# A change to a kernel

A Trainium2 kernel in Tile. Each change is traced through the code before it is run; then its result is given, and at the end why.

## The inputs

From the reference program:

~~~python
D_MODEL = 1024
BATCH = 1
SEQ = 1024
DEPTH = 1
DEC_BATCH = 8
DEC_SEQ = 8
PAST_LEN = 2048
PAGE_SIZE = 128
N_Q_HEADS = 8
N_KV_HEADS = 2
GROUP = N_Q_HEADS // N_KV_HEADS
HEAD_DIM = 64
WINDOW = 128
N_BUCKETS = 32
MAX_DISTANCE = 128
ATTN_WIDTH = N_Q_HEADS * HEAD_DIM
KV_WIDTH = N_KV_HEADS * HEAD_DIM
HG_HEADS = 4
HG_KDIM = 128
HG_VDIM = 128
HG_WIDTH = HG_HEADS * HG_KDIM
HG_VWIDTH = HG_HEADS * HG_VDIM
HG_CHUNK = 64
D_FF = 2816
EPS = 1e-6
F_TINY = 1e-30
SPLIT_SIZES = (ATTN_WIDTH, KV_WIDTH, KV_WIDTH, HG_WIDTH, HG_WIDTH, HG_VWIDTH, HG_VWIDTH, D_MODEL, D_MODEL)
IN_WIDTH = sum(SPLIT_SIZES)
kernel_name = "hybrid_swa_sink_hgrn2_macaron_step"
_first_inputs = setup_inputs
~~~

The reference program's inputs, by name, type and shape:

~~~text
x_prompt: float32 [1, 1024, 1024]
x_sample: float32 [8, 8, 1024]
cache_win_k: float32 [1, 8, 128, 2, 64]
cache_win_v: float32 [1, 8, 128, 2, 64]
state_hgrn: float32 [1, 8, 4, 128, 128]
ffn1_norm: float32 [1, 1024]
ffn1_w1: float32 [1, 1024, 2816]
ffn1_w3: float32 [1, 1024, 2816]
ffn1_w2: float32 [1, 2816, 1024]
mix_norm: float32 [1, 1024]
w_in: float32 [1, 1024, 4864]
q_norm: float32 [1, 64]
k_norm: float32 [1, 64]
sinks: float32 [1, 8]
rel_bias_table: float32 [32, 8]
hgrn_lb_logits: float32 [2, 512]
hg_norm: float32 [1, 128]
w_up_attn: float32 [1, 512, 1024]
w_up_hgrn: float32 [1, 512, 1024]
w_out: float32 [1, 1024, 1024]
ffn2_norm: float32 [1, 1024]
ffn2_w1: float32 [1, 1024, 2816]
ffn2_w3: float32 [1, 1024, 2816]
ffn2_w2: float32 [1, 2816, 1024]
~~~

## The kernel

This version passes the check below. Parts that the changes do not touch are left out, as marked.

~~~python
from contextlib import ExitStack
import concourse.bass as bass
import concourse.tile as tile
from concourse import mybir
from concourse.masks import make_identity
F32 = mybir.dt.float32
F32R = mybir.dt.float32r
AF = mybir.ActivationFunctionType
ALU = mybir.AluOpType
AX = mybir.AxisListType
P = 128
D = 1024
KC = D // P
NP = 1024
NS = 64
NT = NP + NS
DFF = 2816
NF = DFF // P
EPS = 1e-6
HQ = 8
HD = 64
HH = 4
SCALE = HD ** -0.5
NEG = -3.0e38
F_TINY = 1e-30
SB = 6
GATES_A = range(13)
FA, FB, FH = 3.8, 3.8, 3.8
TK = 2
NS_, NL = 0.8, 1.2
U8 = mybir.dt.uint8
RANGES = ((0, 384), (384, 384), (768, 320))
class Layer:
    def __init__(self, tc, ctx, io):
        self.tc, self.nc, self.io = tc, tc.nc, io
        nc = self.nc
        self.cp = ctx.enter_context(tc.tile_pool(name="cp", bufs=1))
        self.pg = ctx.enter_context(tc.tile_pool(name="pg", bufs=1))
        self.ps = ctx.enter_context(tc.tile_pool(name="ps", bufs=8, space=bass.MemoryType.PSUM))
        self.n = 0
        self.clk = 0.0
        self.debt = 0.0
        self.later = []
        self.todo = []
        self.weng = nc.gpsimd
        self.pre = None
        cp = self.cp
        self.ident = cp.tile([P, P], F32, name="ident")
        make_identity(nc, self.ident)
        self.ones = cp.tile([P, P], F32, name="ones")
        nc.vector.memset(self.ones, 1.0)
    def t(self, tag, shape, dt=F32, bufs=None, name=None):
        self.n += 1
        return self.pg.tile(shape, dt, tag=tag, bufs=bufs, name=f"{name or tag}_{self.n}")
    def psum(self, shape=(P, 512)):
        self.n += 1
        return self.ps.tile(list(shape), F32, tag="ps", name=f"ps_{self.n}")
    def page(self, tag, dt=F32):
        bufs = {"h": 8, "p": 6}[tag]
        return self.t(tag, [P, NT], dt, bufs)
    def u_tiles(self, r):
        n = RANGES[r][1]
        return tuple(self.t(f"u{r}", [P, KC, n], F32R, 2) for _ in range(2))
    def us(self, r):
        self.force(("n", r))
        return [(self.u[r][0][:, k, :], self.u[r][1][:, k, :]) for k in range(KC)]
    def split(self, hi, lo, src, eng=None):
        nc = self.nc
        nc.scalar.copy(out=hi, in_=src)
        (eng or nc.vector).tensor_tensor(out=lo, in0=src, in1=hi.bitcast(F32), op=ALU.subtract)
    def weight(self, src, tag, nb):
        nc = self.nc
        shape = [P] + list(src.shape[1:])
        raw = self.t("raw", shape, F32, 2)
        nc.sync.dma_start(out=raw, in_=src)
        hi = self.t(tag, shape, F32R, nb, name=tag + "h")
        lo = self.t(tag, shape, F32R, nb, name=tag + "l")
        self.split(hi, lo, raw, self.weng)
        return hi, lo
    def defer(self, us, fn, key=None):
        self.later.append((self.clk + us, self.n, fn, key))
        self.n += 1
    def tick(self):
        while self.later:
            d = min(self.later, key=lambda x: x[:2])
            if d[0] > self.clk:
                return
            self.later.remove(d)
            d[2]()
    def force(self, key=None):
        while True:
            ds = [x for x in self.later if key is None or x[3] == key]
            if not ds:
                return
            d = min(ds, key=lambda x: x[:2])
            self.later.remove(d)
            d[2]()
    def fill(self, us):
        self.debt += us
        while self.todo and self.debt > 1.9:
            start = self.clk
            self.todo.pop(0)()
            self.debt -= self.clk - start
    def need(self, unit):
        while unit in self.todo:
            self.todo.pop(0)()
    def mm3(self, out, pairs):
        nc = self.nc
        n = len(pairs)
        for i, ((wh, wl), (uh, ul)) in enumerate(pairs):
            nc.tensor.matmul(out, lhsT=wh, rhs=uh, start=(i == 0), stop=False)
            nc.tensor.matmul(out, lhsT=wh, rhs=ul, start=False, stop=False)
            nc.tensor.matmul(out, lhsT=wl, rhs=uh, start=False, stop=(i == n - 1))
            self.clk += 3 * out.shape[-1] / 2400
            if i % TK == TK - 1 or i == n - 1:
                self.tick()
    def rstd(self, ss, shape, inv_n, tag):
        nc = self.nc
        if shape[1] > 64:
            v, r = (self.t("s", [P, 384], F32, SB, name=tag + x)[:shape[0], :shape[1]] for x in "vr")
        else:
            v, r = (self.t(tag + x, [P, shape[1]], F32, 2)[:shape[0]] for x in "vr")
        nc.vector.tensor_scalar(out=v, in0=ss, scalar1=inv_n, scalar2=EPS, op0=ALU.mult, op1=ALU.add)
        nc.scalar.activation(out=r, in_=v, func=AF.Sqrt)
        nc.vector.reciprocal(out=r, in_=r)
        nc.vector.tensor_tensor(out=v, in0=v, in1=r, op=ALU.mult)
        nc.vector.tensor_tensor(out=v, in0=v, in1=r, op=ALU.mult)
        nc.vector.tensor_scalar(out=v, in0=v, scalar1=-0.5, scalar2=1.5, op0=ALU.mult, op1=ALU.add)
        nc.vector.tensor_tensor(out=r, in0=r, in1=v, op=ALU.mult)
        return r
    def load_x(self, weights):
        nc, io = self.nc, self.io
        self.u = [self.u_tiles(r) for r in range(3)]
        self.xp = io["x_prompt"].rearrange("a t d -> (a t) d")
        self.xs = io["x_sample"].rearrange("b t d -> (b t) d")
        grow = self.t("p", [1, D], F32, 6, name="grow")
        nc.scalar.dma_start(out=grow, in_=io["ffn1_norm"])
        gb = self.t("p", [P, D], F32, 6, name="gb")
        for j in range(2):
            pg = self.psum()
            nc.tensor.matmul(pg, lhsT=self.ones[0:1, :], rhs=grow[:, j * 512:(j + 1) * 512], start=True, stop=True)
            nc.vector.tensor_copy(out=gb[:, j * 512:(j + 1) * 512], in_=pg)
        self.h = [self.page("h") for _ in range(KC)]
        warm = self.t("ss", [P, 3], F32, 3)
        nc.scalar.activation(out=warm, in_=self.ones[:, 0:3], func=AF.Sqrt)
        due = iter((2.0, 2.0, 6.0, 10.0, 10.0, 14.0))
        for r in range(3):
            ss = self.t("ss", [P, 3], F32, 3)
            if r == 2:
                nc.vector.memset(ss, 1.0)
            xs = []
            for j in range(3):
                i = r * 3 + j
                m = P if i < 8 else NS
                x = self.t("wb", [P, D], F32, 6, name="x")
                nc.sync.dma_start(out=x[:m], in_=self.xp[i * P:(i + 1) * P, :] if i < 8 else self.xs)
                jk = self.t("p", [P, D], F32, 6, name="jk")
                nc.scalar.activation(out=jk[:m], in_=x[:m], func=AF.Square, accum_out=ss[:m, j:j + 1])
                (nc.gpsimd if r or j == 1 else nc.vector).tensor_tensor(out=jk[:m], in0=x[:m], in1=gb[:m], op=ALU.mult)
                xs.append((jk, m, x))
            rr = self.rstd(ss, [P, 3], 1.0 / D, "x")
            if r == 0:
# ... lines 163 to 171 left out
    def load_part(self, r, j, x, m, rr):
# ... lines 173 to 176 left out
        for half in range(2):
            pu = self.psum((P, 4, P))
            for c in range(4):
                k = half * 4 + c
                nc.tensor.transpose(pu[:, c, :m], x[:m, k * P:(k + 1) * P], self.ident[:m, :m])
            ks = slice(half * 4, half * 4 + 4)
            (nc.vector.tensor_copy if half else nc.scalar.copy)(out=uh[:, ks, c0:c0 + m], in_=pu[:, :, :m])
            nc.vector.tensor_tensor(out=ul[:, ks, c0:c0 + m], in0=pu[:, :, :m], in1=uh[:, ks, c0:c0 + m].bitcast(F32), op=ALU.subtract)
    def load_h(self):
        nc = self.nc
        def load(i):
            m = P if i < 8 else NS
            x = self.t("wb", [P, D], F32, 6, name="x")
            nc.sync.dma_start(out=x[:m], in_=self.xp[i * P:(i + 1) * P, :] if i < 8 else self.xs)
            for half in range(2):
                self.defer(6.0 + 2 * half, lambda half=half: self.h_part(i, x, half), "h")
        for i in range(3, 9):
            self.defer(4.0 * i, lambda i=i: load(i), "h")
    def h_part(self, i, x, half):
        nc = self.nc
        m = P if i < 8 else NS
        ph = self.psum((P, 4, P))
        for c in range(4):
            k = half * 4 + c
            nc.tensor.transpose(ph[:, c, :m], x[:m, k * P:(k + 1) * P], self.ident[:m, :m])
        for c in range(4):
            k = half * 4 + c
            (nc.scalar.copy if c % 2 else nc.vector.tensor_copy)(out=self.h[k][:, i * P:i * P + m], in_=ph[:, c, :m])
    def norm_square(self, g, r, k, fresh=False):
# ... lines 206 to 214 left out
        def sums():
            for b, o in enumerate(offs):
                nc.tensor.matmul(pss[:, b:b + 1], lhsT=sq[:, o:o + P], rhs=self.ones[:, 0:1], start=(k == 0 and b == 0), stop=(k == KC - 1), skip_group_check=True)
        def root():
            rr = self.rstd(pss[:, :3], [P, 3], 1.0 / D, "n")
            dg = self.t("s", [P, 384], F32, SB, name="dg")
            for b, o in enumerate(offs):
                nc.vector.tensor_scalar(out=dg[:, b * P:(b + 1) * P], in0=self.ident, scalar1=rr[:, b:b + 1], scalar2=None, op0=ALU.mult)
            self.defer(4.5, lambda: apply(dg), key)
        def apply(dg):
            pr = self.psum()
            for b, o in enumerate(offs):
                nc.tensor.matmul(pr[:, o:o + P], lhsT=self.ones, rhs=dg[:, b * P:(b + 1) * P], start=True, stop=True, skip_group_check=True)
            rb = self.t("s", [P, 384], F32, SB, name="rb")[:, :n]
            nc.scalar.copy(out=rb, in_=pr[:, :n])
# ... lines 230 to 232 left out
            def high(k):
                w = self.t("s", [P, 384], F32, SB, name="w")[:, :n]
                (nc.vector if k % 3 == 0 else nc.gpsimd).tensor_tensor(out=w, in0=self.h[k][:, r0:r0 + n], in1=rb, op=ALU.mult)
                nc.scalar.activation(out=uh[:, k, :], in_=w, func=AF.Copy, scale=g[:, k:k + 1])
                self.defer(NL, lambda: low(k, w), key)
            def low(k, w):
                nc.vector.scalar_tensor_tensor(out=ul[:, k, :], in0=w, scalar=g[:, k:k + 1], in1=uh[:, k, :].bitcast(F32), op0=ALU.mult, op1=ALU.subtract)
# ... lines 240 to 244 left out
    def w13(self, w1, w3, f):
        return [self.weight(w.rearrange("a (k p) f -> p (a k) f", p=P)[:, :, f * P:(f + 1) * P], "wa", 6) for w in (w1, w3)]
    def ffn(self, w1, w3, w2_, after_chunk=None, after_first=None):
        nc = self.nc
        def stage_a(f):
# ... lines 250 to 252 left out
            for r, (r0, n) in enumerate(RANGES):
                sl = slice(r0, r0 + n)
                pa, pb = self.psum(), self.psum()
                us = self.us(r)
# ... lines 257 to 264 left out
    def two_stage(self, nf, stage_a, w2, scale, after_chunk, after_first=None):
        nc = self.nc
        w2 = w2.rearrange("a (k p) d -> p (a k) d", p=P)
        G = 2
        def stage_b(fs, ps, last):
            self.force("h")
            w = [self.weight(w2[:, f, :].rearrange("p (k d) -> p k d", k=KC), "wb", 6) for f in fs]
            for r, (r0, n) in enumerate(RANGES):
                sl = slice(r0, r0 + n)
                for k in range(KC):
                    po = self.psum()
                    self.mm3(po[:, :n], [((w[i][0][:, k], w[i][1][:, k]), (ps[i][0][:, sl], ps[i][1][:, sl])) for i in range(len(fs))])
                    nc.vector.scalar_tensor_tensor(out=self.h[k][:, sl], in0=po[:, :n], scalar=scale, in1=self.h[k][:, sl], op0=ALU.mult, op1=ALU.add)
                    if last:
                        after_chunk(r, k)
        pend = []
        for f in range(nf):
            pend.append((f, stage_a(f)))
            if f == 0 and after_first:
                after_first()
            if len(pend) == G + 1:
                stage_b([x[0] for x in pend[:G]], [x[1] for x in pend[:G]], False)
                pend = pend[G:]
        while pend:
            now, pend = pend[:G], pend[G:]
            stage_b([x[0] for x in now], [x[1] for x in now], not pend)
# ... lines 291 to 295 left out
        def part(half):
            for j, c0 in enumerate(range(r0, r0 + n, P)):
                m = min(P, r0 + n - c0)
                y = self.t("p", [P, 512], F32, 6, name="y")
                pt = self.psum((P, 4, P))
                for c in range(4):
                    nc.tensor.transpose(pt[:m, c, :], self.h[half * 4 + c][:, c0:c0 + m], self.ident)
                (nc.scalar.copy if (j + half) % 2 else nc.vector.tensor_copy)(out=y[:m], in_=pt[:m].rearrange("p a b -> p (a b)"))
                nc.sync.dma_start(out=(yp[c0:c0 + m, :] if c0 < NP else ys)[:, half * 512:(half + 1) * 512], in_=y[:m])
        if k % 4 == 3:
            self.defer(1.5, lambda: part(k // 4))
    def column(self, name, n):
        c = self.cp.tile([P, n], F32, name="c_" + name)
        with self.nc.allow_non_contiguous_dma(reason="gains"):
            self.nc.scalar.dma_start(out=c, in_=self.io[name].rearrange("a (k p) -> p (a k)", p=P))
        return c
    def make_bias_rows(self):
        nc, io = self.nc, self.io
        tb = self.cp.tile([32, HQ], F32, name="tb")
# ... lines 315 to 323 left out
        for h in range(HQ):
            pr = self.psum()
            nc.tensor.matmul(pr[:, :384], lhsT=lt[:, h, :], rhs=oh, start=True, stop=True)
            r = self.t("s", [P, 384], F32, SB)
            nc.any.tensor_copy(out=r, in_=pr[:, :384])
            nc.sync.dma_start(out=rv[:, h, :], in_=r)
    def small_consts(self):
        nc, io, cp = self.nc, self.io, self.cp
        self.sink_b = cp.tile([P, HQ], F32, name="sink_b")
        nc.scalar.dma_start(out=self.sink_b, in_=io["sinks"].to_broadcast([P, HQ]))
        self.kn_b = cp.tile([P, HD], F32, name="kn_b")
        nc.scalar.dma_start(out=self.kn_b, in_=io["k_norm"].to_broadcast([P, HD]))
        self.qn = cp.tile([P, 1], F32, name="qn")
        self.hg = cp.tile([P, 1], F32, name="hg")
        with nc.allow_non_contiguous_dma(reason="gains"):
            for j in range(2):
                nc.scalar.dma_start(out=self.qn[j * HD:(j + 1) * HD, :], in_=io["q_norm"].rearrange("a d -> d a"))
            nc.scalar.dma_start(out=self.hg, in_=io["hg_norm"].rearrange("a d -> d a"))
        self.bones2 = cp.tile([P, 2], F32, name="bones2")
        nc.scalar.dma_start(out=self.bones2, in_=io["c_bones2"])
        self.sink_s = cp.tile([P, 2], F32, name="sink_s")
# ... lines 345 to 351 left out
        lg = cp.tile([P, 2, HH], F32, name="lg")
# ... lines 353 to 355 left out
        self.lb = cp.tile([P, HH], F32, name="lb")
        self.omlb = cp.tile([P, HH], F32, name="omlb")
        mx = cp.tile([P, HH], F32, name="lbmx")
# ... lines 359 to 366 left out
    def proj_units(self, load, evac):
        w = []
        def unit(r):
            if not w:
                w.extend(load())
            r0, n = RANGES[r]
            pa = self.psum()
            self.mm3(pa[:, :n], [((w[0][:, k], w[1][:, k]), u) for k, u in enumerate(self.us(r))])
            evac(pa[:, :n], r0, n)
        return [lambda r=r: unit(r) for r in range(3)]
    def w_in(self, c0):
        return self.weight(self.win[:, :, c0:c0 + P], "wa", 6)
    def proj_tok_units(self, c0, evac):
        ws = []
        def unit(i):
            if not ws:
                ws.extend(self.weight(self.win[:, 4 * j:4 * j + 4, c0:c0 + 256], "wa", 6) for j in range(2))
            m = P if i < 8 else NS
            sl = slice(i % 3 * P, i % 3 * P + m)
            pa = self.psum()
            self.mm3(pa[:m, :256], [((u[0][:, sl], u[1][:, sl]), (ws[k // 4][0][:, k % 4], ws[k // 4][1][:, k % 4])) for k, u in enumerate(self.us(i // 3))])
            evac(i, pa[:m, :256], m)
        return [lambda i=i: unit(i) for i in range(9)]
    def keys_values(self):
        nc, io = self.nc, self.io
        self.kT = self.page("h")
        self.v = self.t("wb", [P, 8, P], F32, 6, name="v")
        kna = self.t("wb", [P, 8, P], F32, 6, name="kna")
        def evac(i, pa, m):
            ss = self.t("kss", [P, 2], F32, 2)
            for kv in range(2):
                jk = self.t("s", [P, 384], F32, SB, name="jk")
                nc.scalar.activation(out=jk[:m, :HD], in_=pa[:, kv * HD:(kv + 1) * HD], func=AF.Square, accum_out=ss[:m, kv:kv + 1])
            r = self.rstd(ss[:m], [m, 2], 1.0 / HD, "k")
            kn = kna[:, i, :] if i < 8 else self.t("s", [P, 384], F32, SB, name="kn")
            for kv in range(2):
                nc.vector.scalar_tensor_tensor(out=kn[:m, kv * HD:(kv + 1) * HD], in0=pa[:, kv * HD:(kv + 1) * HD], scalar=r[:, kv:kv + 1], in1=self.kn_b[:m], op0=ALU.mult, op1=ALU.mult)
            vt = self.v[:, i, :] if i < 8 else self.v_s
            nc.scalar.copy(out=vt, in_=pa[:, P:2 * P])
# ... lines 406 to 411 left out
            def back():
                pt = self.psum()
                nc.tensor.transpose(pt[:, :m], kn[:m, :P], self.ident[:m, :m])
                nc.scalar.copy(out=self.kT[:, i * P:i * P + m], in_=pt[:, :m])
            self.defer(6.0, back, "k")
        for unit in self.proj_tok_units(512, evac):
            unit()
        for name in ("k", "v"):
            nc.scalar.dma_start(
# ... lines 421 to 423 left out
    def queries(self):
# ... lines 425 to 427 left out
        for c in range(4):
            def load(c=c):
                raw = self.t("raw", [P, KC, 2, HD], F32, 2)
                for j in range(2):
                    nc.sync.dma_start(out=raw[:, :, j, :], in_=self.win[:, :, j * 256 + c * HD:j * 256 + (c + 1) * HD])
                hi = self.t("wa", [P, KC, P], F32R, 6, name="wah")
                lo = self.t("wa", [P, KC, P], F32R, 6, name="wal")
                self.split(hi, lo, raw.rearrange("p k a b -> p k (a b)"))
                return hi, lo
            def evac(pa, r0, n, c=c):
                sq = self.t("s", [P, 384], F32, SB, name="sqq")
                nc.scalar.activation(out=sq[:, :n], in_=pa, func=AF.Square)
                nc.vector.tensor_scalar(out=self.q[c][:, r0:r0 + n], in0=pa, scalar1=self.qn, scalar2=None, op0=ALU.mult)
                nb = n // P
                def sums():
                    pss = self.psum()
                    for b in range(nb):
                        nc.tensor.matmul(pss[:, 2 * b:2 * b + 2], lhsT=sq[:, b * P:(b + 1) * P], rhs=self.bones2, start=True, stop=True)
                    nc.vector.tensor_copy(out=ssq[:, r0 // P:r0 // P + nb, :, c], in_=pss[:, :2 * nb].rearrange("p (b k) -> p b k", k=2))
                    if n % P:
                        pb = self.psum()
                        nc.tensor.matmul(pb[:, :NS], lhsT=self.bones128, rhs=sq[:, nb * P:n], start=True, stop=True)
                        nc.vector.tensor_copy(out=sss[:, c, :], in_=pb[:, :NS])
                self.defer(2.0, sums, "q")
            for unit in self.proj_units(load, evac):
                unit()
        self.fill(3.0)
        self.force("q")
        self.force("k")
        self.rs = self.rstd(ssq.rearrange("p b k c -> p (b k c)"), [P, 64], 1.0 / HD, "q")
        nc.vector.tensor_scalar(out=self.rs, in0=self.rs, scalar1=SCALE, scalar2=None, op0=ALU.mult)
        rss = self.rstd(sss.rearrange("p c n -> p (c n)"), [P, 4 * NS], 1.0 / HD, "s")
        for c in range(4):
            nc.vector.scalar_tensor_tensor(
                out=self.qs[:, :, c, :], in0=self.q[c][:, NP:].rearrange("p (b t) -> p b t", t=8), scalar=SCALE,
                in1=rss[:, c * NS:(c + 1) * NS].rearrange("p (b t) -> p b t", t=8), op0=ALU.mult, op1=ALU.mult)
    def softmax(self, st, sink, g, tag):
        nc = self.nc
        mx = self.t(tag + "mx", [P, g], F32, 6)
        nm = self.t(tag + "nm", [P, g], F32, 6)
        es = self.t(tag + "es", [P, g], F32, 6)
        den = self.t(tag + "dn", [P, g], F32, 6)
        nc.vector.tensor_reduce(out=mx, in_=st, axis=AX.X, op=ALU.max)
        nc.vector.tensor_tensor(out=mx, in0=mx, in1=sink, op=ALU.max)
        nc.vector.tensor_scalar(out=nm, in0=mx, scalar1=-1.0, scalar2=None, op0=ALU.mult)
        nc.vector.tensor_tensor(out=es, in0=sink, in1=mx, op=ALU.subtract)
        nc.scalar.activation(out=es, in_=es, func=AF.Exp)
        for c in range(g):
            nc.scalar.activation(out=st[:, c, :], in_=st[:, c, :], func=AF.Exp, bias=nm[:, c:c + 1], accum_out=den[:, c:c + 1])
        nc.vector.tensor_tensor(out=den, in0=den, in1=es, op=ALU.add)
        nc.vector.reciprocal(out=den, in_=den)
        return den
    def scores(self, blk):
        nc = self.nc
        w = 256 if blk else P
        k0 = (blk - 1) * P if blk else 0
        q0 = blk * P
        sts = []
        for kv in range(2):
            hs = slice(kv * HD, (kv + 1) * HD)
            st = self.t("p", [P, 4, w], F32, 6, name="st")
            for cp in range(2):
                pq = self.psum((P, 2, 256))
                for i in range(2):
                    c = 2 * cp + i
                    nc.tensor.matmul(pq[:, i, :w], lhsT=self.q[c][hs, q0:q0 + P], rhs=self.kT[hs, k0:k0 + w], start=True, stop=True)
                for i in range(2):
                    c = 2 * cp + i
                    h = kv * 4 + c
                    nc.vector.scalar_tensor_tensor(
                        out=st[:, c, :], in0=pq[:, i, :w], scalar=self.rs[:, blk * 8 + h:blk * 8 + h + 1],
                        in1=self.bias[h // 4][:, h % 4, 256 - w:], op0=ALU.mult, op1=ALU.add)
            sts.append((st, self.softmax(st, self.sink_b[:, kv * 4:kv * 4 + 4], 4, "a")))
            self.fill(FA)
        return sts
    def attend(self, blk, sts):
        nc = self.nc
        nj = 2 if blk else 1
        k0 = blk - 1 if blk else 0
        q0 = blk * P
        pts = []
        for kv in range(2):
            pT = self.t("p", [P, nj, 4, P], F32, 6, name="pT")
            for j in range(nj):
                pp = self.psum((P, 4, P))
                for c in range(4):
                    nc.tensor.transpose(pp[:, c, :], sts[kv][0][:, c, j * P:(j + 1) * P], self.ident)
                (nc.scalar.copy if j else nc.vector.tensor_copy)(out=pT[:, j], in_=pp)
            pts.append(pT)
            self.fill(FB)
        o = self.t("o", [P, 4, 2, HD], F32, 1)
        for kv in range(2):
            hs = slice(kv * HD, (kv + 1) * HD)
            po = self.psum((P, 4, HD + HD))
            for c in range(4):
                for j in range(nj):
                    nc.tensor.matmul(po[:, c, :HD], lhsT=pts[kv][:, j, c, :], rhs=self.v[:, k0 + j, hs], start=(j == 0), stop=(j == nj - 1))
            nc.vector.tensor_tensor(out=o[:, :, kv, :], in0=po[:, :, :HD], in1=sts[kv][1].unsqueeze(2).to_broadcast([P, 4, HD]), op=ALU.mult)
        def back():
            pt = self.psum((P, 4, P))
            for c in range(4):
                nc.tensor.transpose(pt[:, c, :], o[:, c].rearrange("p k d -> p (k d)"), self.ident)
            for c in range(4):
                nc.scalar.copy(out=self.q[c][:, q0:q0 + P], in_=pt[:, c, :])
        self.defer(2.0, back, "o")
        self.fill(FB)
    def attend_sample(self):
        nc, io = self.nc, self.io
        e4 = self.t("p", [8, 4, P], F32, 6, name="e4")
        nc.scalar.dma_start(out=e4, in_=io["c_e4"])
        kc = self.t("wb", [P, 8, P], F32, 6, name="kc")
        vc = self.t("wb", [P, 8, P], F32, 6, name="vc")
        nc.scalar.dma_start(out=kc, in_=io["cache_win_k"].rearrange("a b j k d -> j (a b) (k d)"))
        nc.scalar.dma_start(out=vc, in_=io["cache_win_v"].rearrange("a b j k d -> j (a b) (k d)"))
        kcT = self.t("wb", [P, 8, P], F32, 6, name="kcT")
        for g in range(2):
            pp = self.psum((P, 4, P))
            for b in range(4):
                nc.tensor.transpose(pp[:, b, :], kc[:, g * 4 + b, :], self.ident)
            nc.scalar.copy(out=kcT[:, g * 4:g * 4 + 4, :], in_=pp)
        pb = self.psum((P, 2, 256))
        for kv in range(2):
            for c in range(4):
                nc.tensor.matmul(pb[:, kv, :136], lhsT=e4[:, c, :], rhs=self.bias[kv][0:8, c, 0:136], start=(c == 0), stop=(c == 3))
        bc = self.t("p", [P, 2, P], F32, 6, name="bc")
        bn = self.t("p", [P, 2, 2, NS], F32, 6, name="bn")
        nc.scalar.copy(out=bc, in_=pb[:, :, :P])
        nc.vector.memset(bn, NEG)
        for b in range(8):
            hf, rows = b // 4, slice((b % 4) * 32, (b % 4) * 32 + 32)
            nc.vector.tensor_copy(out=bn[rows, hf, :, b * 8:b * 8 + 8], in_=pb[rows, :, P:P + 8])
        po = self.psum((P, 2, 2, HD))
        rden = {}
        for kv in range(2):
            hs = slice(kv * HD, (kv + 1) * HD)
            pq = self.psum((P, 2, 256))
            for hf in range(2):
                for b in range(4):
                    nc.tensor.matmul(pq[b * 32:(b + 1) * 32, hf, :P], lhsT=self.qs[hs, hf * 4 + b].rearrange("p c t -> p (c t)"),
                                     rhs=kcT[hs, hf * 4 + b, :], start=True, stop=True)
                nc.tensor.matmul(pq[:, hf, P:P + NS], lhsT=self.qs[hs, hf * 4:hf * 4 + 4].rearrange("p b c t -> p (b c t)"),
                                 rhs=self.kT[hs, NP:NT], start=True, stop=True)
            st = self.t("p", [P, 2, P + NS], F32, 6, name="sst")
            for hf in range(2):
                nc.vector.tensor_tensor(out=st[:, hf, :P], in0=pq[:, hf, :P], in1=bc[:, kv, :], op=ALU.add)
                nc.vector.tensor_tensor(out=st[:, hf, P:], in0=pq[:, hf, P:P + NS], in1=bn[:, hf, kv, :], op=ALU.add)
            rden[kv] = self.softmax(st, self.sink_s[:, kv:kv + 1].to_broadcast([P, 2]), 2, "b")
            self.fill(6.0)
            pT = self.t("p", [P, 2, 2, P], F32, 6, name="spT")
            pp = self.psum((P, 2, 2, P))
            for hf in range(2):
                nc.tensor.transpose(pp[:, hf, 0, :], st[:, hf, :P], self.ident)
                nc.tensor.transpose(pp[:NS, hf, 1, :], st[:, hf, P:], self.ident)
                nc.scalar.copy(out=pT[:, hf, 0, :], in_=pp[:, hf, 0, :])
                nc.scalar.copy(out=pT[:NS, hf, 1, :], in_=pp[:NS, hf, 1, :])
            self.fill(3.0)
            for hf in range(2):
                nc.tensor.matmul(po[:, hf, kv, :], lhsT=pT[:NS, hf, 1, :], rhs=self.v_s[:, hs], start=True, stop=False, skip_group_check=True)
                for b in range(4):
                    nc.tensor.matmul(po[b * 32:(b + 1) * 32, hf, kv, :], lhsT=pT[:, hf, 0, b * 32:(b + 1) * 32],
                                     rhs=vc[:, hf * 4 + b, hs], start=False, stop=(b == 3), skip_group_check=True)
        o = self.t("o", [P, 4, 2, HD], F32, 1)
        for kv in range(2):
            nc.vector.tensor_tensor(out=o[:, :2, kv, :], in0=po[:, :, kv, :], in1=rden[kv].unsqueeze(2).to_broadcast([P, 2, HD]), op=ALU.mult)
        self.fill(2.0)
        pt = self.psum((P, 2, P))
# ... lines 594 to 598 left out
    def attention(self):
# ... lines 600 to 608 left out
        prev = None
        for blk in range(8):
            sts = self.scores(blk)
            if prev is not None:
                self.attend(blk - 1, prev)
            prev = sts
        self.attend(7, prev)
        self.force("o")
# ... lines 617 to 619 left out
    def hgrn_values(self, pair):
        nc = self.nc
        vs, vp = [], []
        def evac(i, pa, m):
            if not vs:
                vs.extend(self.t("wb", [P, 8, P], F32, 6, name="hv") for _ in range(2))
                vp.extend(self.t("hvs", [P, P], F32, 4) for _ in range(2))
            if i < 8:
                for j in range(2):
                    nc.any.tensor_copy(out=vs[j][:, i, :], in_=pa[:, j * P:(j + 1) * P])
            else:
                t = self.t("s", [P, 384], F32, SB, name="hvt")
                nc.any.tensor_copy(out=t[:m, :256], in_=pa)
                pp = self.psum()
                nc.tensor.matmul(pp[:, :256], lhsT=self.epad, rhs=t[:m, :256], start=True, stop=True)
                for j in range(2):
                    nc.any.tensor_copy(out=vp[j], in_=pp[:, j * P:(j + 1) * P])
        return (vs, vp), self.proj_tok_units(1792 + pair * 256, evac)
    def hgrn_proj(self, h):
        nc = self.nc
        tiles = []
        def alloc():
            tiles.extend(self.hgrn_tiles())
        def evac_q(pa, r0, n):
            if not tiles:
                alloc()
            qf, ke, f, qx, qff, kef, ff = tiles
            e = min(n, NP - 1 - r0)
            nc.scalar.activation(out=qff[:, r0 + 1:r0 + 1 + e], in_=pa[:, :e], func=AF.Silu)
            if r0 + n > NP:
                nc.scalar.activation(out=qx[:, 2, 15:16], in_=pa[:, e:e + 1], func=AF.Silu)
                nc.scalar.activation(out=qf[:, 8, :].rearrange("p (b t) -> p b t", t=16)[:, :, 1:9],
                                     in_=pa[:, e + 1:].rearrange("p (b t) -> p b t", t=8), func=AF.Silu)
        def evac_f(pa, r0, n):
            qf, ke, f, qx, qff, kef, ff = tiles
            e = min(n, NP - r0)
            sg = self.t("s", [P, 384], F32, SB, name="sg")
            nc.scalar.activation(out=sg[:, :n], in_=pa, func=AF.Sigmoid)
            nc.vector.tensor_scalar(out=sg[:, :n], in0=sg[:, :n], scalar1=self.omlb[:, h:h + 1], scalar2=self.lb[:, h:h + 1], op0=ALU.mult, op1=ALU.add)
            parts = [(kef[:, r0:r0 + e], ff[:, r0:r0 + e], sg[:, :e])]
            if e < n:
                sv = [x[:, 8, :].rearrange("p (b t) -> p b t", t=16)[:, :, 0:8] for x in (ke, f)]
                parts.append((sv[0], sv[1], sg[:, e:n].rearrange("p (b t) -> p b t", t=8)))
            for ko, fo, s in parts:
                nc.vector.tensor_scalar(out=ko, in0=s, scalar1=-1.0, scalar2=1.0, op0=ALU.mult, op1=ALU.add)
                nc.vector.tensor_scalar(out=fo, in0=s, scalar1=F_TINY, scalar2=None, op0=ALU.max)
        units = self.proj_units(lambda: self.w_in(768 + h * P), evac_q) + self.proj_units(lambda: self.w_in(1280 + h * P), evac_f)
        return tiles, units
    def hgrn_tiles(self):
        nc = self.nc
# ... lines 670 to 672 left out
        qx = self.t("qx", [P, 3, P], F32, 1)
# ... lines 674 to 682 left out
    def hgrn_head(self, h, tiles, v, vp):
        nc, io = self.nc, self.io
        qf, ke, f, qx, qff, kef, ff = tiles
        at = self.attT[h % 2]
        for lv in range(7):
# ... lines 688 to 692 left out
            for c in range(8):
                nc.tensor.matmul(pl[:, c], lhsT=ke[:, c, :], rhs=qv[:, c, :, 1, :], start=True, stop=True)
            av = at.rearrange("p c (b two m) -> p c b two m", two=2, m=m)
            mk = self.lmask[:, lv, :].rearrange("p (b m) -> p b m", m=m)
            nc.vector.copy_predicated(out=av[:, :8, :, 1, :].rearrange("p c b m -> p (c b) m"),
                                      mask=self.lmask8(lv, m, nb), data=pl.rearrange("p c b m -> p (c b) m"))
            if nch == 9:
                p9 = self.psum((P, nb, m)) if nb * m == 512 else self.psum()[:, :64].rearrange("p (b m) -> p b m", m=m)
                nc.tensor.matmul(p9, lhsT=ke[:, 8, :], rhs=qv[:, 8, :, 1, :], start=True, stop=True)
                nc.vector.copy_predicated(out=av[:, 8, :, 1, :], mask=mk, data=p9)
            q3 = qff[:, :nch * P].rearrange("p (b two m) -> p b two m", two=2, m=m)
# ... lines 704 to 709 left out
            nc.vector.tensor_tensor(out=tl, in0=tl, in1=tu, op=ALU.mult)
            self.fill(FH)
        s = self.t("wb", [P, 8, P], F32, 6, name="st8")
        kt = self.t("h", [P, 9, P], F32, 8, name="kt")
        for g in range(3):
# ... lines 715 to 718 left out
            nc.any.tensor_copy(out=kt[:, cs[0]:cs[-1] + 1, :], in_=pp[:, :len(cs), :])
        self.fill(FH)
        for g in range(2):
            pu = self.psum((P, 4, P))
            for c in range(4):
                nc.tensor.matmul(pu[:, c, :], lhsT=kt[:, g * 4 + c, :], rhs=v[:, g * 4 + c, :], start=True, stop=True)
            for i in range(4):
                c = g * 4 + i
# ... lines 727 to 732 left out
        nc.sync.dma_start(out=s0, in_=io["state_hgrn"][0, :, h].rearrange("b k v -> k b v"))
        self.fill(FH)
        on = self.t("h", [P, 9, P], F32, 8, name="on")
        ss = self.t("oss", [P, 9], F32, 2)
        pos = []
        for g in range(2):
            po = self.psum((P, 4, P))
            for i in range(4):
                c = g * 4 + i
                nc.tensor.matmul(po[:, i, :], lhsT=at[:, c, :], rhs=v[:, c, :], start=True, stop=(c == 0))
                if c:
                    nc.tensor.matmul(po[:, i, :], lhsT=qf[:, c, :], rhs=s[:, c - 1, :], start=False, stop=True)
            pos.append(po)
        px = self.psum()
        q8 = qf[:, 8, :].rearrange("p (b two t) -> p b two t", two=2, t=16)
        for j in range(2):
            nc.vector.tensor_copy(out=qx[:, j, :].rearrange("p (b two t) -> p b two t", two=2, t=16)[:, :, j, :], in_=q8[:, :, j, :])
        nc.tensor.matmul(px[:, :P], lhsT=at[:, 8, :], rhs=vp, start=True, stop=False, skip_group_check=True)
        nc.tensor.matmul(px[:32, :P], lhsT=qx[:, 2, :32], rhs=s[:, 7, :], start=False, stop=False, skip_group_check=True)
        for b in range(8):
            r = slice((b // 2) * 32, (b // 2) * 32 + 32)
            nc.tensor.matmul(px[r, :P], lhsT=qx[:, b % 2, r], rhs=s0[:, b, :], start=False, stop=(b == 7), skip_group_check=True)
        pos.append(px.rearrange("p (c v) -> p c v", v=P))
        for c in range(9):
            jk = self.t("s", [P, 384], F32, SB, name="jk")
            nc.scalar.activation(out=jk[:, :P], in_=pos[c // 4][:, c % 4, :], func=AF.Square, accum_out=ss[:, c:c + 1])
        r = self.rstd(ss, [P, 9], 1.0 / P, "o")
        for g in range(3):
            n = 4 if g < 2 else 1
            nc.vector.tensor_tensor(out=on[:, g * 4:g * 4 + n, :], in0=pos[g][:, :n, :], in1=r[:, g * 4:g * 4 + n].unsqueeze(2).to_broadcast([P, n, P]), op=ALU.mult)
        self.fill(FH)
        vm = self.t("h", [P, 8, P], F32, 8, name="vm")
        for b in range(8):
            nc.any.tensor_scalar(out=vm[:, b, :], in0=vp, scalar1=self.bmask[:, b:b + 1], scalar2=None, op0=ALU.mult)
        tot = f[:, 8, :].rearrange("p (b t) -> p b t", t=16)[:, :, 0]
        for g in range(2):
            pn = self.psum((P, 4, P))
            nc.tensor.matmul(pn, lhsT=kt[:, 8, :], rhs=vm[:, g * 4:g * 4 + 4, :], start=True, stop=True)
            for i in range(4):
                b = g * 4 + i
                nc.vector.scalar_tensor_tensor(out=vm[:, b, :], in0=s0[:, b, :], scalar=tot[:, b:b + 1], in1=pn[:, i, :], op0=ALU.mult, op1=ALU.add)
        nc.sync.dma_start(out=io["sample_state"][0, :, h].rearrange("b k v -> k b v"), in_=vm)
        self.fill(FH)
        ot = self.page("h")
        for g in range(3):
            n = 4 if g < 2 else 1
            pt = self.psum((P, 4, P))
            for i in range(n):
                nc.tensor.transpose(pt[:, i, :], on[:, g * 4 + i, :], self.ident)
            pf = pt.rearrange("p a b -> p (a b)")
            if g == 0:
                nc.scalar.activation(out=ot[:, 0:511], in_=pf[:, 1:512], func=AF.Copy, scale=self.hg)
            elif g == 1:
                nc.scalar.activation(out=ot[:, 511:1023], in_=pf, func=AF.Copy, scale=self.hg)
            else:
                nc.scalar.activation(out=ot[:, 1023:1024], in_=pf[:, 15:16], func=AF.Copy, scale=self.hg)
                nc.scalar.activation(out=ot[:, NP:].rearrange("p (b t) -> p b t", t=8),
                                     in_=pf[:, :P].rearrange("p (b t) -> p b t", t=16)[:, :, 1:9], func=AF.Copy, scale=self.hg)
        nc.sync.dma_start(out=self.or_d[h], in_=ot)
    def lmask8(self, lv, m, nb):
        return self.lmask[:, lv, :].rearrange("p (b m) -> p b m", m=m).unsqueeze(1).to_broadcast([P, 8, nb, m])
    def hgrn(self):
        nc = self.nc
        self.or_d = self.tc.dram_tile([HH, P, NT], F32, name="or_d")
        self.attT = [self.t("h", [P, 9, P], F32, 8, name="attT") for _ in range(2)]
        for a in self.attT:
            nc.gpsimd.memset(a, 0.0)
        for h in range(HH):
            self.need(self.hu[h][1][-1])
            self.need(self.hv[h // 2][1][-1])
            vs, vp = self.hv[h // 2][0]
            self.hgrn_head(h, self.hu[h][0], vs[h % 2], vp[h % 2])
    def plan(self):
        nc = self.nc
        self.gate_d = self.tc.dram_tile([20, P, NT], F32, name="gate_d")
        def gate(j):
            def evac(pa, r0, n):
                t = self.t("s", [P, 384], F32, SB, name="gt")
                nc.any.tensor_copy(out=t[:, :n], in_=pa)
                nc.sync.dma_start(out=self.gate_d[j][:, r0:r0 + n], in_=t[:, :n])
            return self.proj_units(lambda: self.w_in(2304 + j * P), evac)
        g = [gate(j) for j in range(20)]
        self.hu = [self.hgrn_proj(h) for h in range(HH)]
        self.hv = [self.hgrn_values(p) for p in range(2)]
        todo = []
        for j in GATES_A:
            todo += g[j]
        todo += self.hv[0][1] + self.hu[0][1]
        todo += g[GATES_A[-1] + 1] + self.hu[1][1] + g[GATES_A[-1] + 2]
        todo += self.hv[1][1] + self.hu[2][1] + g[GATES_A[-1] + 3] + self.hu[3][1]
        rest = g[GATES_A[-1] + 4:]
        for x in rest[:-3]:
            todo += x
        for r in range(3):
            todo += [x[r] for x in rest[-3:]]
        self.todo = todo
    def gated_load(self, r, c):
        nc = self.nc
        r0, n = RANGES[r]
        sl = slice(r0, r0 + n)
        x = self.t("wb", [P, 2, 384], F32, 6, name="gx")[:, :, :n]
        for j in range(2):
            src = self.att_d[2 * c + j] if c < 2 else (self.or_d, self.gate_d)[j][c - 2]
            nc.sync.dma_start(out=x[:, j, :], in_=src[:, sl])
        if c >= 2:
            nc.scalar.activation(out=x[:, 1, :], in_=x[:, 1, :], func=AF.Silu)
            nc.vector.tensor_tensor(out=x[:, 0, :], in0=x[:, 0, :], in1=x[:, 1, :], op=ALU.mult)
        self.gx[r, c] = x
    def gated(self, r):
        for c in range(6):
            if (r, c) not in self.gx:
                self.gated_load(r, c)
        self.u[r] = self.u_tiles(r)
        uh, ul = self.u[r]
        for c in range(6):
            x = self.gx.pop((r, c))
            if c < 2:
                self.split(uh[:, 2 * c:2 * c + 2, :], ul[:, 2 * c:2 * c + 2, :], x)
            else:
                self.split(uh[:, c + 2, :], ul[:, c + 2, :], x[:, 0, :])
    def mix(self, after_chunk):
        nc, io = self.nc, self.io
        self.weng = nc.gpsimd
        self.win = io["w_in"].rearrange("a (k p) c -> p (a k) c", p=P)
        mp = self.t("h", [P, 9 * P], F32, 8, name="mp")
        mc = mp[:, 0:264]
        nc.scalar.dma_start(out=mc, in_=io["c_mix"])
        self.qs = mp[:, 264:520].rearrange("p (b c t) -> p b c t", b=8, c=4)
        self.sss = mp[:, 520:776].rearrange("p (c n) -> p c n", c=4)
        self.v_s = mp[:NS, 776:904]
        self.ssq = mp[:, 904:968].rearrange("p (b k c) -> p b k c", b=8, k=2)
        self.bones128, self.bmask = mc[:, :P], mc[:, 2 * P:2 * P + 8]
        self.epad = mc[:NS, P:2 * P]
        self.lmask = mp[:, 968:1080].bitcast(U8).rearrange("p (l t) -> p l t", l=7)
        lm = self.t("p", [P, 7, 64], F32, 6, name="lm")
        nc.scalar.dma_start(out=lm, in_=io["c_lmask"])
        nc.vector.tensor_copy(out=self.lmask, in_=lm)
        h_d = self.tc.dram_tile([KC, P, NT], F32, name="h_d")
        for k in range(KC):
            nc.scalar.dma_start(out=h_d[k], in_=self.h[k])
        self.gx = {}
        self.plan()
        self.attention()
        self.hgrn()
        for c in range(5):
            self.gated_load(0, c)
# ... lines 879 to 881 left out
        def up_weights(c):
            raw = self.t("raw", [P, 8, P], F32, 2)
            cs = slice(c * P, (c + 1) * P)
            for j in range(2):
                nc.sync.dma_start(out=raw[j * HD:(j + 1) * HD, 0:4, :],
                                  in_=wa_[:, j * 256:(j + 1) * 256, cs].rearrange("a (k p) d -> p (a k) d", p=HD))
            nc.sync.dma_start(out=raw[:, 4:8, :], in_=wr_[:, :, cs])
            hi = self.t("wa", [P, KC, P], F32R, 6, name="wuh")
            lo = self.t("wa", [P, KC, P], F32R, 6, name="wul")
            self.split(hi, lo, raw)
            return hi, lo, self.page("p", F32R), self.page("p", F32R)
        def stage_a_range(c, r, hi, lo, ph, pl):
            r0, n = RANGES[r]
            sl = slice(r0, r0 + n)
            us = self.us(r)
            ms = []
            for j in range(2):
# ... lines 899 to 903 left out
                nc.vector.tensor_tensor(out=g, in0=g, in1=pa[:, :n], op=ALU.mult)
                ms.append(g)
            nc.vector.tensor_tensor(out=ms[0], in0=ms[0], in1=ms[1], op=ALU.add)
            self.split(ph[:, sl], pl[:, sl], ms[0])
# ... lines 908 to 917 left out
        def stage_a(c):
            w = early.pop(c, None)
            if w is None:
                w = up_weights(c)
                for r in range(3):
                    stage_a_range(c, r, *w)
            return w[2:]
        self.weng = nc.vector
        self.two_stage(8, stage_a, io["w_out"], 1.0, after_chunk)
def body(tc, io):
    with ExitStack() as ctx:
        L = Layer(tc, ctx, io)
        L.weng = tc.nc.vector
        def weights():
            L.pre = L.w13(io["ffn1_w1"], io["ffn1_w3"], 0)
        L.load_x(weights)
        g2, g3 = L.column("mix_norm", KC), L.column("ffn2_norm", KC)
        def first():
            L.load_h()
            L.small_consts()
            L.make_bias_rows()
        L.ffn(io["ffn1_w1"], io["ffn1_w3"], io["ffn1_w2"], after_chunk=lambda r, k: L.norm_square(g2, r, k), after_first=first)
        L.mix(lambda r, k: L.norm_square(g3, r, k, fresh=True))
        L.ffn(io["ffn2_w1"], io["ffn2_w3"], io["ffn2_w2"], after_chunk=L.store_y)
        L.force()
def constants():
# ... lines 944 to 954 left out
    r = np.arange(P)
    bones2 = (r[:, None] // HD == np.arange(2)[None]).astype(np.float32)
    e4 = np.zeros((8, 4, P), np.float32)
    for row in range(P):
        e4[row % 8, row // 8 % 4, row] = 1
    mixc = np.zeros((P, 264), np.float32)
    mixc[:, :P] = r[:, None] // HD == r[None] // HD
    for t in range(NS):
        mixc[t, P + t // 8 * 16 + t % 8] = 1
# ... lines 964 to 970 left out
_INS = [
# ... lines 972 to 975 left out
_OUTS = [
# ... lines 977 to 980 left out
def kernel(**inputs):
# ... lines 982 to 987 left out
    for name, a in {**given, **constants()}.items():
        arrays[f"in_{name}"] = a
        io[name] = nc.dram_tensor(f"in_{name}", a.shape, mybir.dt.from_np(a.dtype), kind="ExternalInput").ap()
    for name, shape in _OUTS:
        io[name] = nc.dram_tensor(f"out_{name}", shape, F32, kind="ExternalOutput").ap()
# ... lines 993 to 997 left out
~~~

## The check

Each version is built for the chip and then run in the instruction-level simulator with its race detector on. The run must end, and the outputs must be finite and agree with the reference within bounds. A version can fail by a data race, a semaphore race, a deadlock, NaN or inf, wrong values, a read of memory that it has not written, or a refusal by the build. The simulator fills memory that was never written with NaN and refuses most reads of bytes that still belong to an earlier tile. Tile gives a tile its slot at its first write; tiles of one tag take their slots in the order in which the code first writes them, while other ready work may be reordered; a deadlock over slots is found when the kernel is built.

## Change 1, to the kernel above

~~~diff
--- before.py
+++ after.py
@@ -24,7 +24,6 @@
 NEG = -3.0e38
 F_TINY = 1e-30
 SB = 6
-GATES_A = range(13)
 FA, FB, FH = 3.8, 3.8, 3.8
 TK = 2
 NS_, NL = 0.8, 1.2
@@ -101,9 +100,11 @@
             start = self.clk
             self.todo.pop(0)()
             self.debt -= self.clk - start
-    def need(self, unit):
-        while unit in self.todo:
-            self.todo.pop(0)()
+    def need(self, units):
+        for unit in units:
+            if unit in self.todo:
+                self.todo.remove(unit)
+                unit()
     def mm3(self, out, pairs):
         nc = self.nc
         n = len(pairs)
@@ -482,22 +483,24 @@
         w = 256 if blk else P
         k0 = (blk - 1) * P if blk else 0
         q0 = blk * P
-        sts = []
-        for kv in range(2):
-            hs = slice(kv * HD, (kv + 1) * HD)
-            st = self.t("p", [P, 4, w], F32, 6, name="st")
-            for cp in range(2):
-                pq = self.psum((P, 2, 256))
-                for i in range(2):
-                    c = 2 * cp + i
-                    nc.tensor.matmul(pq[:, i, :w], lhsT=self.q[c][hs, q0:q0 + P], rhs=self.kT[hs, k0:k0 + w], start=True, stop=True)
+        st = [self.t("p", [P, 4, w], F32, 6, name="st") for _ in range(2)]
+        for cp in range(2):
+            pq = [self.psum((P, 2, 256)) for _ in range(2)]
+            for i in range(2):
+                c = 2 * cp + i
+                for kv in range(2):
+                    hs = slice(kv * HD, (kv + 1) * HD)
+                    nc.tensor.matmul(pq[kv][:, i, :w], lhsT=self.q[c][hs, q0:q0 + P], rhs=self.kT[hs, k0:k0 + w], start=True, stop=True)
+            for kv in range(2):
                 for i in range(2):
                     c = 2 * cp + i
                     h = kv * 4 + c
                     nc.vector.scalar_tensor_tensor(
-                        out=st[:, c, :], in0=pq[:, i, :w], scalar=self.rs[:, blk * 8 + h:blk * 8 + h + 1],
+                        out=st[kv][:, c, :], in0=pq[kv][:, i, :w], scalar=self.rs[:, blk * 8 + h:blk * 8 + h + 1],
                         in1=self.bias[h // 4][:, h % 4, 256 - w:], op0=ALU.mult, op1=ALU.add)
-            sts.append((st, self.softmax(st, self.sink_b[:, kv * 4:kv * 4 + 4], 4, "a")))
+        sts = []
+        for kv in range(2):
+            sts.append((st[kv], self.softmax(st[kv], self.sink_b[:, kv * 4:kv * 4 + 4], 4, "a")))
             self.fill(FA)
         return sts
     def attend(self, blk, sts):
@@ -798,8 +801,13 @@
         for a in self.attT:
             nc.gpsimd.memset(a, 0.0)
         for h in range(HH):
-            self.need(self.hu[h][1][-1])
-            self.need(self.hv[h // 2][1][-1])
+            first = self.hv[h // 2][1] if h % 2 == 0 else []
+            first = first + self.hu[h][1]
+            if h == 0:
+                self.todo = first + self.todo
+            self.need(first)
+            if h + 1 < HH:
+                self.todo = (self.hv[(h + 1) // 2][1] if h % 2 else []) + self.hu[h + 1][1] + self.todo
             vs, vp = self.hv[h // 2][0]
             self.hgrn_head(h, self.hu[h][0], vs[h % 2], vp[h % 2])
     def plan(self):
@@ -814,18 +822,8 @@
         g = [gate(j) for j in range(20)]
         self.hu = [self.hgrn_proj(h) for h in range(HH)]
         self.hv = [self.hgrn_values(p) for p in range(2)]
-        todo = []
-        for j in GATES_A:
-            todo += g[j]
-        todo += self.hv[0][1] + self.hu[0][1]
-        todo += g[GATES_A[-1] + 1] + self.hu[1][1] + g[GATES_A[-1] + 2]
-        todo += self.hv[1][1] + self.hu[2][1] + g[GATES_A[-1] + 3] + self.hu[3][1]
-        rest = g[GATES_A[-1] + 4:]
-        for x in rest[:-3]:
-            todo += x
-        for r in range(3):
-            todo += [x[r] for x in rest[-3:]]
-        self.todo = todo
+        self.todo = [x for j in range(17) for x in g[j]]
+        self.todo += [g[j][r] for r in range(3) for j in range(17, 20)]
     def gated_load(self, r, c):
         nc = self.nc
         r0, n = RANGES[r]
~~~

### Trace

1. The hunks, in order.
 - `GATES_A` is removed.
 - `need` takes a list and runs only the listed units, out of `self.todo`.
 - `scores` makes both `st` tiles (tag "p") and two `pq` tiles (tag "ps") per `cp`, with the kv matmuls interleaved.
 - `hgrn` prepends `hv`/`hu` units to `self.todo` before and between heads.
 - `plan` now queues gates only: 0..16 gate by gate, then 17..19 range by range. Tags reached through the units include "wa" (6), "raw" (2), "s" (6), "ps" (8), "wb" (6).

2. `GATES_A`: its printed readers were all in `plan`, and all are gone. `need` has printed callers only in `hgrn`, and these pass lists. Part of `attention` is left out, so a caller there cannot be examined. List membership on lambdas goes by identity, and the lists in `self.hu[h][1]` hold the same objects that were prepended. That naming question closes.

3. `scores`, operands. For kv=0, `hs` is partitions 0..63; for kv=1 it is 64..127, the same in `self.q[c]` and `self.kT`. Could two row tiles in flight write one bank? The Trainium skill's PSUM page says that different row tiles must not access one bank at the same time. Here `pq[0]` and `pq[1]` are separate [P,2,256] fp32 tiles of 2 KiB each, so they occupy two banks. The two `i` halves inside one bank come from the same row tile, and each is a single `start=True, stop=True` matmul, so a cleared bit destroys no data. Clean.

4. `scores`, indices. `h = kv * 4 + c`, so `h // 4` = kv and `h % 4` = c, and `st[kv][:, c, :]` receives the same data as before. All four c are written over cp = 0, 1 before `softmax`. `sts` keeps its order: kv=0, then kv=1.

5. `scores`, slots. For block b: two `st` of b-1, two `st` of b, then two `pT` of b-1 make six "p" tiles. Each `st` is released by the transposes of its `attend`, which depend on nothing that comes later. Two PSUM tiles are open at once out of eight, and both are evacuated by the same `cp` trip. This closes too.

6. `plan`: does the gate set survive? Gates 0..16 with three units each, plus 17..19 for each r, make 60 units, as before. The tail order for 17..19 is the same. What differs is that `hv` and `hu` are absent and come in later at the front of the list.

7. The front insertion means that gates may be half done when new units jump ahead. What does a half-done gate hold? `proj_units` does `w.extend(load())` once, and `w_in` takes two "wa" tiles (`hi`, `lo`, `nb` = 6). The r=2 unit reads them last, so an opened gate keeps 2 of the 6 "wa" slots. Three gates opened together hold all 6. The tail `[g[j][r] for r in range(3) for j in range(17, 20)]` opens exactly three.

8. The demand of the inserted units: a first `hv` unit runs `ws.extend(self.weight(... "wa", 6) for j in range(2))`, which is 4 "wa" tiles. With one gate open, 2 + 4 = 6 fits. With two or three open it cannot fit until an open gate finishes.

9. Where the queue stands, by hand. A unit costs 8·3·n/2400: 3.84 for n=384 and 3.2 for n=320, so a gate costs 10.88.
 - Printed fills through attention: `queries` 3.0; `attend_sample` 2·(6+3)+2 = 20; eight blocks of 2·3.8 + 3·3.8 = 19, making 152. The total is 175.
 - The loop runs while `self.debt > 1.9`. Fifteen gates and two units make 170.88, leaving 4.12, so one more runs: 174.08. Gates 0..15 are done and the debt is 0.92.

10. Head 0. `self.todo = first + self.todo` and `need(first)` run `hv[0]` and `hu[0]` whole; `need` leaves the debt alone. No gate is open at this moment, so "wa" suffices. Then `hu[1][1]` goes in front of g16, g17r0, g18r0, g19r0, g17r1 and so on.

11. Fills in head 0: one in each of 7 levels, then after `kt`, after the `s0` load, after `on`, and after the `sample_state` store. That makes 11·3.8 = 41.8, and with 0.92 the budget is 42.72. `hu[1]` takes 21.76 and g16 takes 10.88, giving 32.64. g17r0 gives 36.48 and g18r0 gives 40.32. The remaining debt of 2.40 exceeds 1.9, so g19r0 runs as well: 44.16. Head 0 ends with g17, g18 and g19 all opened, and their r=1 and r=2 units still queued.

12. Before head 1's body: `need(hu[1][1])` finds nothing left. With h = 1, `self.hv[(h + 1) // 2][1] if h % 2` is `hv[1]`, so the list becomes nine `hv[1]` units, six `hu[2]` units, g17r1, and so on. Head 1's first fill leaves a debt of -1.44 + 3.8 = 2.36, so `hv[1]` unit 0 is traced at once.

13. Is that a true cycle or only a delay? The first write of `hv[1]`'s `hi` needs a "wa" slot. All six belong to g17..g19, and each is released only after its gate's r=2 matmuls. Those matmuls write new `pa = self.psum()` tiles of tag "ps". In code order, `hv[1]` unit 0's `pa` comes earlier in that tag, and its first write is a matmul reading `ws`. Tiles of one tag are first written in code order, so g17r1's `pa` waits for `hv[1]`'s `pa`, which waits for `ws`, which waits for g17r2. Reordering other ready work cannot pass this, since it would break the tag order. The cycle is real.

14. Sensitivity to unseen lines. Parts of `attention`, `attend_sample` and `hgrn_head` are left out. If one level skips its fill, the budget is 38.92: after 36.48 the debt is 2.44, and g18r0 still runs. Two gates open leave 2 slots against the 4 needed, and the cycle stands. Some extra microseconds of fill would keep the gates in their r=1 units, equally open.

15. The passing order escaped this: there the range-ordered tail was the end of `todo`, with every `hv` and `hu` ahead of it, so nothing asking for "wa" was inserted between its r=0 and r=2 units.

16. The remaining place: `hu[1]` is now traced from head 0's first fill, whereas the old order put g13 ahead of it. Both precede `kt` in head 0. `hgrn_tiles` is mostly left out, so its tags cannot be checked further.

17. Weighing: the `scores` rewrite is sound, and the bookkeeping runs every unit. The fault is slot exhaustion of "wa" when `hv[1]` is inserted ahead of three opened gates, closed into a cycle by the order of tag "ps". It does not depend on runtime timing, because `fill` runs on build-time counts. The forecast is a deadlock found when the kernel is built.

Verdict before the run: it deadlocks (chance of passing: 8 in 100).

### Result

The version deadlocked.

~~~text
DeadlockException: Deadlock detected!
Tile wah_1639_11526 (needed by I-11528, InstTensorCopy from kernel.py::68) is waiting for a slot of tag 'wa' of pool 'pg' (bufs=6); all of that tag's slots are held by wah_1594_11257, wah_1602_11312, wah_1623_11408, wal_1595_11258, wal_1603_11313, wal_1624_11409.
Tile raw_1668_11874 (needed by I-11875, InstDMACopy from kernel.py::74) is waiting for a slot of tag 'raw' of pool 'pg' (bufs=2); all of that tag's slots are held by raw_1638_11524, raw_1641_11530.
Tile qx_1675_11908 (needed by I-11912, InstMemset from kernel.py::680) is waiting for a slot of tag 'qx' of pool 'pg' (bufs=1); all of that tag's slots are held by qx_1565_10964.
Tile qf_1724_12254 (needed by I-12258, InstMemset from kernel.py::677) is waiting for a slot of tag 'p' of pool 'pg' (bufs=6); all of that tag's slots are held by f_1564_10963, f_1674_11907, ke_1563_10962, ke_1673_11906, qf_1562_10961, qf_1672_11905.
If the tiles on a line above must be live at the same time, raise bufs= for their tag or give some of them another tag.
  line 991, in kernel: with tile.TileContext(nc) as tc:
~~~

## Trying a fix

Steps 11 to 13 found it: `wah_1639` is the waiting `hv[1]` weight, and the three `wah`/`wal` pairs from 1594 to 1624 belong to gates 17..19. The repair keeps that range-ordered tail behind every inserted `hv`/`hu` unit, `hu[3]` included.

~~~diff
--- before.py
+++ after.py
@@ -808,5 +808,5 @@
             self.need(first)
             if h + 1 < HH:
-                self.todo = (self.hv[(h + 1) // 2][1] if h % 2 else []) + self.hu[h + 1][1] + self.todo
+                self.todo = (self.hv[(h + 1) // 2][1] if h % 2 else []) + self.hu[h + 1][1] + self.todo + (self.tail if h + 2 == HH else [])
             vs, vp = self.hv[h // 2][0]
             self.hgrn_head(h, self.hu[h][0], vs[h % 2], vp[h % 2])
@@ -824,5 +824,5 @@
         self.hv = [self.hgrn_values(p) for p in range(2)]
         self.todo = [x for j in range(17) for x in g[j]]
-        self.todo += [g[j][r] for r in range(3) for j in range(17, 20)]
+        self.tail = [g[j][r] for r in range(3) for j in range(17, 20)]
     def gated_load(self, r, c):
         nc = self.nc
~~~

Before the tail joins behind `hu[3]`, at most one gate is open, so "wa" holds 2 + 4 = 6. The queue empties in head 0 and leaves a debt of about 10, so head 1 opens with five `hv[1]` units. By the printed fills the tail ends in head 3. The "qx" and "p" waits look like consequences. Left-out lines and values that the simulator has not yet compared remain the risk. Chance of passing: 82 in 100.

The patched version passed the check.

The run confirms the whole patched version, which was not run on a chip. The patch cures the fault: both edits act together, and the front insertion remains. It gives up the overlap of the range-ordered tail with head 0. The printed fills alone leave head 0's last two fills without a unit. The tile names in the message of change 1 show all three tail gates opened before head 0's last fill, so the queue of the patched version likely empties earlier, and the debt of about 10 and the five `hv[1]` units are likely counted too low. The run does not show the debt, the five `hv[1]` units or the end in head 3; those counts rest partly on left-out lines.

## Why change 1 failed

The rule comes from the check's statement: a Tile tile needs a slot at its first write, and one tag's tiles are first written in code order. A unit put at the front of a queue must therefore find its slots without the units it has overtaken, where those units still have to write later tiles of a tag that it uses too. Before the change nothing overtook an opened gate, because the whole of `todo` was laid out once in `plan`.

On a chip. The build stops while the instructions are being ordered, so no program exists and nothing reaches a chip.

The trace in hindsight. Steps 9 to 12 decided it in that three gates are open when `hv[1]` asks for "wa". Their sums follow from the printed fills, but the message contradicts the timing in step 11. Its sums open g18 and g19 in head 0's last two fills, between which the code names three tiles (`vm` and two `pn`). After `wal_1603`, the PSUM tile and `gt` of g18 and before the `raw` of `wah_1623`, sixteen names remain, which is what the code makes between the fill after the `s0` load and the fill after `on`. So g19 was opened one fill earlier, the debt in step 9 was likely counted too low, a gate was likely open in step 10, and the r=1 unit of g17 had likely run by the end of head 0, against step 11. The three gates stay open either way. The run of change 1 settles the doubt of step 14 about unseen fills as far as the three opened gates go. The "ps" link in step 13 is only likely, since the message lists "wa", "raw", "qx" and "p" but not "ps". The patched version passes with the "qx" and "p" tiles left as they were, so those waits likely followed from the first. Steps 14 and 16 rested partly on left-out lines.

To carry over. When a change inserts work at the front of a queue, count the slots of each tag that half-finished units still hold at that point, using the build-time fill arithmetic, and compare the sum with the inserted unit's demand and with `bufs`.
